# A change to a kernel

A Trainium2 kernel in Tile. Each change is traced through the code before it is run; then its result is given, and at the end why.

## The inputs

From the reference program:

~~~python
D_MODEL = 1024
BATCH = 1
SEQ = 128
DEPTH = 2
DEC_BATCH = 1
DEC_SEQ = 256
PAST_LEN = 128
GRID_W = 64
N_EVEN = (DEPTH + 1) // 2
N_ODD = DEPTH // 2
MLA_HEADS = 8
Q_LORA = 384
KV_LORA = 256
QK_NOPE = 64
QK_ROPE = 32
V_HEAD = 64
CONV_CH = 512
CONV_W = 31
CONV_PAD = CONV_W // 2
GQA_HEADS = 16
GQA_KV_HEADS = 4
GQA_HEAD_DIM = 64
D_FF = 2816
MACARON = 0.5
N_MOD = 9
Q_BLOCK = 128
ROPE_BASE = 10000.0
EPS = 1e-6
IN_A = Q_LORA + KV_LORA + QK_ROPE + 2 * CONV_CH
MIX_A = MLA_HEADS * V_HEAD + CONV_CH
IN_C = (GQA_HEADS + 2 * GQA_KV_HEADS) * GQA_HEAD_DIM
MIX_C = GQA_HEADS * GQA_HEAD_DIM
kernel_name = 'hybrid_mla_conformer_gqa_diffusion_step'
~~~

The reference program's inputs, by name, type and shape:

~~~text
x_prompt: float32 [1, 128, 1024]
x_sample: float32 [1, 256, 1024]
cache_mla_ckv: float32 [1, 1, 128, 256]
cache_mla_krope: float32 [1, 1, 128, 32]
cache_gqa_k: float32 [1, 1, 128, 4, 64]
cache_gqa_v: float32 [1, 1, 128, 4, 64]
c: float32 [1, 1024]
c_ctx: float32 [1024]
g_ff1: float32 [2, 1024]
w_ff1_in: float32 [2, 1024, 5632]
w_ff1_out: float32 [2, 2816, 1024]
g_mix: float32 [2, 1024]
g_ff2: float32 [2, 1024]
w_ff2_in: float32 [2, 1024, 5632]
w_ff2_out: float32 [2, 2816, 1024]
w_mod: float32 [2, 1024, 9216]
b_mod: float32 [2, 9216]
w_in_a: float32 [1, 1024, 1696]
g_q_lora: float32 [1, 384]
w_q_up: float32 [1, 384, 768]
g_kv_lora: float32 [1, 256]
w_kv_up: float32 [1, 256, 1024]
w_dw: float32 [1, 31, 512]
b_dw: float32 [1, 512]
g_conv_ln: float32 [1, 512]
b_conv_ln: float32 [1, 512]
w_out_a: float32 [1, 1024, 1024]
w_in_c: float32 [1, 1024, 1536]
g_q_head: float32 [1, 64]
g_k_head: float32 [1, 64]
w_out_c: float32 [1, 1024, 1024]
g_final: float32 [1024]
~~~

## The kernel

This version passes the check below. Parts that the changes do not touch are left out, as marked.

~~~python
from collections import deque
import concourse.bass as bass
import concourse.tile as tile
from concourse import mybir
F32 = mybir.dt.float32
F32R = mybir.dt.float32r
BF16 = mybir.dt.bfloat16
I32 = mybir.dt.int32
AF = mybir.ActivationFunctionType
ALU = mybir.AluOpType
AX = mybir.AxisListType
PSUM = bass.MemoryType.PSUM
P = 128
D = 1024
ND = D // P
DFF = 2816
NF = DFF // P
NH = NF // 2
T = 384
TL = 256
TC = T - TL
TB = T + 2
UN = 2048
EPS = 1e-6
NRAW = 3
NRAWM = 2
BG1 = 4
BG2 = 8
PN = 2
NPC = 1
EV = 0
PB = (4, 2, 2)
ORD = (0, 1, 2, 3, 4, 5, 6)
FPOS = (4, 3, 2, 1)
NP_A = 0
NP_FFN = 512
NP_MIX = 1024
SEG = ((0, TL, 0), (TL, T, 1))
# ... lines 39 to 46 stand in the diff
class Step:
# ... lines 48 to 58 stand in the diff
    def run(self):
        nc, tc, a = self.nc, self.tc, self.a
        with tc.tile_pool(name="const", bufs=1) as const, \
                tc.tile_pool(name="raw", bufs=NRAW) as rawp, \
                tc.tile_pool(name="split", bufs=2) as splitp, \
                tc.tile_pool(name="tmp", bufs=2) as tmp, \
                tc.tile_pool(name="pmm", bufs=PB[0], space=PSUM) as pmm, \
                tc.tile_pool(name="ptr", bufs=PB[1], space=PSUM) as ptr, \
                tc.tile_pool(name="pax", bufs=PB[2], space=PSUM) as pax:
            self.const, self.rawp, self.splitp, self.tmp = const, rawp, splitp, tmp
            self.pmm, self.ptr, self.pax = pmm, ptr, pax
            self.body()
    def ps_mm(self):
        return self.pmm.tile([P, 512], F32, tag="mm", name="ps_mm")
    def ps_tr(self):
        return self.ptr.tile([P, 512], F32, tag="tr", name="ps_tr")
    def ps_ax(self):
        return self.pax.tile([P, 512], F32, tag="ax", name="ps_ax")
    def tb(self, tag, cols=T, bufs=None, dt=F32):
        return self.tmp.tile([P, cols], dt, tag=tag, name=tag, bufs=bufs)
    def setup(self):
        nc, a, const = self.nc, self.a, self.const
        c = lambda shape, name, dt=F32: const.tile(shape, dt, tag=name, name=name)
        self.vec = c([P, NV], "vec")
        self.cst = c([P, NK], "cst")
        self.X = c([P, ND, T], "X")
        self.Hh = c([P, ND, TB], "Hh", F32R)
        self.Hl = c([P, ND, TB], "Hl", F32R)
        self.R = c([P, T], "R")
        self.ssq = c([P, T], "ssq")
        self.epad = c([P, ND, 32], "epad")
        nc.scalar.dma_start(out=self.vec, in_=a["vec"])
        nc.scalar.dma_start(out=self.cst, in_=a["cst"])
        nc.vector.memset(self.epad, 0.0)
        self.hsel = self.cst[:, K_HSEL:K_HSEL + 2]
        self.one = self.cst[:, K_COL:K_COL + 1]
        self.ident = self.cst[:, K_ID:K_ID + P]
        self.ones = self.cst[:, K_ONE:K_ONE + P]
        nc.scalar.activation(self.epad[:, :, 0:2],
                             self.vec[:, V_C:V_C + 2 * ND].rearrange("p (k c) -> p k c", c=2), AF.Silu)
    def load_e(self):
        self.eb = self.ffnp.tile([P, 2, D], F32, tag="eb", name="eb")
        self.nc.scalar.dma_start(out=self.eb, in_=self.a["cc"].unsqueeze(0).to_broadcast([P, 2, D]))
        self.nc.scalar.activation(self.eb, self.eb, AF.Silu)
# ... lines 103 to 109 stand in the diff
            units = rings[r]
            while loaded[r] < min(n, len(units)):
                s = units[loaded[r]]
                pool = self.rawp if r == "raw" else self.ffnp
# ... lines 114 to 122 stand in the diff
            s.lo = self.splitp.tile([P, UN], F32R, tag="lo", name="wlo")
            n = s.cols
            self.nc.scalar.copy(s.hi[:, :n], s.raw[:, :n])
            m = n - self.npool * n // UN
            for eng, c0, c1 in ((self.nc.gpsimd, m, n), (self.nc.vector, 0, m)):
                if c1 > c0:
                    eng.tensor_tensor(out=s.lo[:, c0:c1], in0=s.raw[:, c0:c1],
                                      in1=s.hi[:, c0:c1].bitcast(F32), op=ALU.subtract)
            done_split.add(id(s))
        consumed = set()
        def retire():
# ... lines 134 to 140 stand in the diff
            for x in steps[i:]:
                if x.ap is not None and x.split:
                    if id(x) not in done_split:
                        if x.raw is None:
                            break
                        split(x)
                        consumed.add(id(x))
                        retire()
                    want += 1
                    if want == 2:
                        break
            if prev is not None and prev.post:
                prev.post()
            if s.mm:
                s.mm(s)
            while self.mid:
# ... lines 157 to 163 stand in the diff
            prev = s
        if prev is not None and prev.post:
            prev.post()
        while self.later:
            due, self.later = self.later, []
            for f in due:
                f()
    def pop_mid(self):
        if self.mid:
            self.mid.pop(0)()
    def pop_bg(self, n):
        for _ in range(n):
# ... lines 176 to 180 left out
            self.bg.insert(1, q) if len(self.bg) else self.bg.append(q)
    def mm3(self, out, hi, lo, rh, rl, start, stop):
        mm = self.nc.tensor.matmul
        mm(out, lhsT=lo, rhs=rh, start=start, stop=False)
        mm(out, lhsT=hi, rhs=rl, start=False, stop=False)
        mm(out, lhsT=hi, rhs=rh, start=False, stop=stop)
    def mod_steps(self, l, v):
        nc = self.nc
        st = {}
        def mm_u(u):
            def mm(s):
                if u == 0:
                    st["ps"] = self.ps_ax()
                ps = st["ps"]
                for kk in range(2):
                    for j in range(4):
                        nc.tensor.matmul(ps[32 * j:32 * j + 32, 0:256],
                                         lhsT=self.epad[:, 2 * u + kk, :],
                                         rhs=s.raw[:, kk * D + 256 * j:kk * D + 256 * j + 256],
                                         start=(u == 0 and kk == 0), stop=(u == 3 and kk == 1),
                                         tile_position=(0, 32 * j))
            return mm
        def post():
            sb = self.tb("g")[:, 0:256]
            nc.scalar.copy(sb, st["ps"][:, 0:256])
            def fin():
                ps = self.ps_ax()
                for h in range(2):
                    nc.tensor.matmul(ps[:, 8 * h:8 * h + 8], lhsT=sb[:, P * h:P * h + P],
                                     rhs=self.cst[:, K_MSEL:K_MSEL + 8], start=True, stop=True)
                m = self.const.tile([P, ND, 2], F32, tag=f"mod{l}_{v}", name=f"mod{l}_{v}")
                o = V_BMOD + (l * 9 + v) * ND
                b = self.vec[:, o:o + ND].rearrange("p (j h) -> p h j", h=2).unsqueeze(3)
                nc.vector.tensor_tensor(out=m.rearrange("p (j h) c -> p h j c", h=2),
                                        in0=ps[:, 0:16].rearrange("p (h j c) -> p h j c", h=2, c=2),
# ... lines 216 to 227 stand in the diff
                for d in range(2):
                    for c in range(2):
                        out = raw[:, d]
                        if c == 0:
                            out = self.ffnp.tile([P, D], BF16, tag="junk", name="junk")
                        nc.vector.scalar_tensor_tensor(out=out, in0=raw[:, d], scalar=1.0, in1=self.eb[:, c],
                                                       op0=ALU.mult, op1=ALU.mult,
                                                       accum_out=st["m"][:, 2 * u + d, c:c + 1])
            return go
        def post():
            m = st["m"]
            o = V_BMOD + (l * 9 + v) * ND
            nc.vector.tensor_tensor(out=m, in0=m, in1=self.vec[:, o:o + ND].unsqueeze(2).to_broadcast([P, ND, 2]),
                                    op=ALU.add)
            self.mod_finish(l, v, m)
        return [Step(self.a["wmt"][l, v, u], UN, False, unit(u), post if u == 3 else None, "rawm") for u in range(4)]
    def mod_finish(self, l, v, m):
        nc = self.nc
        if v in (SC1, SCM, SC2):
            g = {SC1: V_GF1, SCM: V_GMIX, SC2: V_GF2}[v] + l * ND
            nc.vector.scalar_tensor_tensor(
                out=m, in0=m, scalar=1.0,
                in1=self.vec[:, g:g + ND].unsqueeze(2).to_broadcast([P, ND, 2]),
                op0=ALU.add, op1=ALU.mult)
# ... lines 252 to 270 stand in the diff
        if d == 0:
            nc.scalar.activation(self.ssq, self.X[:, d, :], AF.Square)
        else:
            sq = self.tb("sq", 399)[:, :T]
            nc.scalar.activation(sq, self.X[:, d, :], AF.Square)
            nc.gpsimd.tensor_tensor(out=self.ssq, in0=self.ssq, in1=sq, op=ALU.add)
    def sum_r(self):
        ps = self.ps_ax()
        for t in range(3):
            self.nc.tensor.matmul(ps[:, t:t + 1], lhsT=self.ssq[:, t * P:t * P + P], rhs=self.one, start=True, stop=True)
        r = self.tb("r3", 3)
        self.rsqrt(r, ps[:, 0:3], 3, 1.0 / D)
        self.spread(self.R, r)
    def spread(self, out, r):
        ps = self.ps_ax()
        g = r.shape[1] // 3
        n = P // g
        for t in range(3):
            for i in range(g):
                kw = {"tile_position": (0, n * i)} if g > 1 else {}
                self.nc.tensor.matmul(ps[n * i:n * i + n, t * P:t * P + P],
                                      lhsT=r[:, g * t + i:g * t + i + 1].to_broadcast([P, n]), rhs=self.ident,
                                      start=True, stop=True, **kw)
        self.nc.scalar.copy(out, ps[:, :T])
    def rsqrt(self, out, src, n, scale):
        ve = self.nc.vector
        v, w = self.tb("rsv", 16)[:, :n], self.tb("rsw", 16)[:, :n]
        ve.tensor_scalar(out=v, in0=src, scalar1=scale, scalar2=EPS, op0=ALU.mult, op1=ALU.add)
        ve.tensor_scalar(out=out.bitcast(I32), in0=v.bitcast(I32), scalar1=-0.5, scalar2=float(0x5F3759DF),
                         op0=ALU.mult, op1=ALU.add)
        for _ in range(3):
            ve.tensor_tensor(out=w, in0=out, in1=out, op=ALU.mult)
            ve.scalar_tensor_tensor(out=w, in0=w, scalar=-0.5, in1=v, op0=ALU.mult, op1=ALU.mult)
            ve.scalar_tensor_tensor(out=out, in0=w, scalar=1.5, in1=out, op0=ALU.add, op1=ALU.mult)
    def resid(self, d, ps, gate, nxt):
        nc = self.nc
        for s0, s1, c in SEG:
            nc.vector.scalar_tensor_tensor(
# ... lines 309 to 315 stand in the diff
    def ffn(self, l, which, fill_in, fill_out, nxt, before=()):
        nc = self.nc
        wi, wo = self.a["wi"][l, which], self.a["wo"][l, which]
        gkey = (l, (G1, G2)[which])
# ... lines 320 to 341 stand in the diff
                    nc.vector.tensor_copy(ba, pa[:, T:TB])
                    ta = self.tb("ta")
                    nc.vector.tensor_tensor(out=ta, in0=pa[:, :T], in1=self.R, op=ALU.mult)
                    sa = self.tb("sa")
                    for s0, s1, c in SEG:
                        nc.scalar.activation(sa[:, s0:s1], ta[:, s0:s1], AF.Silu, bias=ba[:, c:c + 1])
                    bb = self.tb("bb", 2)
                    nc.vector.tensor_copy(bb, pb[:, T:TB])
                    t2 = self.tb("t2")
                    nc.vector.tensor_tensor(out=t2, in0=pb[:, :T], in1=self.R, op=ALU.mult)
                    g = self.tb("g")
                    for s0, s1, c in SEG:
                        nc.vector.scalar_tensor_tensor(
                            out=g[:, s0:s1], in0=t2[:, s0:s1], scalar=bb[:, c:c + 1], in1=sa[:, s0:s1],
# ... lines 356 to 362 stand in the diff
                        st["p"] = self.ps_mm()
                    hi = s.hi[:, :NH * P].rearrange("p (k m) -> p k m", m=P)
                    lo = s.lo[:, :NH * P].rearrange("p (k m) -> p k m", m=P)
                    for k in range(NH):
                        f = h * NH + k
                        self.mm3(st["p"][:, :T], hi[:, k], lo[:, k], Gh[:, f], Gl[:, f], f == 0, f == NF - 1)
                def post():
                    self.resid(d, st["p"], self.mods[gkey], nxt)
                return Step(wo[d, h], NH * P, True, mm, post if h else None)
            fill = deque(fill_in)
# ... lines 373 to 378 stand in the diff
            steps.extend(fill)
            fill = deque(fill_out)
            n, m = len(fill), 0
            for d in range(ND):
                st = {}
                for h in range(2):
                    steps.append(out_step(d, h, st))
                    while fill and m < (2 * d + h + 1) * n / (2 * ND - 2):
                        steps.append(fill.popleft())
                        m += 1
            steps.extend(fill)
            self.stream(steps)
    def in_unit(self, ap, posts):
        st = {}
        def mm(s):
            ps = [self.ps_mm() for _ in posts]
            st["p"] = ps
            hi = s.hi.rearrange("p (a k m) -> p a k m", a=2, m=P)
            lo = s.lo.rearrange("p (a k m) -> p a k m", a=2, m=P)
            for k in range(ND):
                for i, p in enumerate(ps):
                    self.mm3(p[:, :TB], hi[:, i, k], lo[:, i, k], self.Hh[:, k], self.Hl[:, k],
                             k == 0, k == ND - 1)
                if k == 4:
                    self.pop_mid()
        def post():
            for f, p in zip(posts, st["p"]):
                f(p)
        return Step(ap, UN, True, mm, post)
    def norm_in(self, ps, out):
        nc = self.nc
        b = self.tb("ba", 2)
        nc.vector.tensor_copy(b, ps[:, T:TB])
        t = self.tb("ta")
        nc.vector.tensor_tensor(out=t, in0=ps[:, :T], in1=self.R, op=ALU.mult)
        for s0, s1, c in SEG:
# ... lines 415 to 425 left out
    def attention(self, pool, heads, MXh, MXl, pairs):
        nc = self.nc
        S = {}
# ... lines 429 to 434 left out
                    kw = {"tile_position": (rows.start, 0)} if pairs else {}
# ... lines 436 to 439 left out
        def softmax(h):
            s0, s1 = S.pop(h)
            sc, nsc = heads[h][4], heads[h][5]
# ... lines 443 to 464 left out
        def pv(hs):
            pts = []
            for h in hs:
# ... lines 468 to 470 left out
                ta, tb = self.ps_tr(), self.ps_tr()
# ... lines 472 to 500 left out
    def out_steps(self, w, MXh, MXl, gate, nxt):
        steps = []
        def step(u):
            st = {}
            def mm(s):
                hi = s.hi.rearrange("p (a k m) -> p a k m", a=2, m=P)
                lo = s.lo.rearrange("p (a k m) -> p a k m", a=2, m=P)
                st["p"] = [self.ps_mm(), self.ps_mm()]
                for k in range(ND):
                    for i, p in enumerate(st["p"]):
                        self.mm3(p[:, :T], hi[:, i, k], lo[:, i, k], MXh[:, k], MXl[:, k], k == 0, k == ND - 1)
            def post():
                for i, p in enumerate(st["p"]):
                    self.resid(2 * u + i, p, gate(), nxt)
            return Step(w[u], UN, True, mm, post)
        return [step(u) for u in range(ND // 2)]
    def mixer_a(self, l, fill, nxt):
        nc, a, tc = self.nc, self.a, self.tc
        with tc.tile_pool(name="ma", bufs=1, reuse_waits="tile") as mp:
# ... lines 520 to 526 left out
            with tc.tile_pool(name="map", bufs=1, reuse_waits="tile") as pp:
# ... lines 528 to 541 left out
                def p_cq(i):
                    def f(ps):
# ... lines 544 to 552 left out
                        if i == 2:
                            def sums():
# ... lines 555 to 560 left out
                                sc = float(96) ** -0.5
# ... lines 562 to 567 left out
                    def f(ps):
                        self.norm_in(ps, cat[:, i, P:512])
                        sq = pp.tile([P, T], F32, tag="sqk", name="sqk", bufs=2)
                        nc.scalar.activation(sq, cat[:, i, P:512], AF.Square)
                        kvs.append(sq)
                        if i == 1:
                            self.later.append(ckv_norm)
# ... lines 575 to 598 left out
                    def f(ps):
                        b = self.tb("ba", 2)
                        nc.vector.tensor_copy(b, ps[:, T:TB])
                        t = self.tb("ta")
                        nc.vector.tensor_tensor(out=t, in0=ps[:, :T], in1=self.R, op=ALU.mult)
                        ua[j] = (t, b)
# ... lines 605 to 607 left out
                    def f(ps):
                        b = self.tb("bb", 2)
                        nc.vector.tensor_copy(b, ps[:, T:TB])
                        t = self.tb("t2")
                        nc.vector.tensor_tensor(out=t, in0=ps[:, :T], in1=self.R, op=ALU.mult)
                        g = self.tb("sa")
                        for s0, s1, c in SEG:
                            nc.scalar.activation(g[:, s0:s1], t[:, s0:s1], AF.Sigmoid, bias=b[:, c:c + 1])
                        at, ab = ua[j]
                        for (s0, s1, c), o in zip(SEG, (15, 286)):
                            nc.vector.scalar_tensor_tensor(out=ub[j][:, o:o + s1 - s0], in0=at[:, s0:s1],
                                                           scalar=ab[:, c:c + 1], in1=g[:, s0:s1],
                                                           op0=ALU.add, op1=ALU.mult)
                        taps(j)
# ... lines 622 to 642 left out
                def q_step(u):
                    st = {}
                    def mm(s):
                        hi = s.hi[:, :1536].rearrange("p (h k m) -> p h k m", h=4, m=P)
                        lo = s.lo[:, :1536].rearrange("p (h k m) -> p h k m", h=4, m=P)
                        st["p"] = []
                        for h in range(4):
                            p = self.ps_mm()
                            st["p"].append(p)
                            for k in range(3):
                                self.mm3(p[:, :T], hi[:, h, k], lo[:, h, k], cqh[:, k], cql[:, k], k == 0, k == 2)
                    def post():
                        for h, p in enumerate(st["p"]):
                            nc.vector.tensor_tensor(out=qT[4 * u + h], in0=p[:, :T], in1=ropeq[:, h % 2], op=ALU.mult)
                    return Step(a["wqu"][u], 1536, True, mm, post)
                def kv_step():
                    st = {}
                    def mm(s):
                        hi = s.hi.rearrange("p (k m) -> p k m", k=2)
# ... lines 662 to 681 left out
                def bg(s):
                    post = s.post
                    def f():
                        if post:
                            post()
                        self.pop_bg(BG1)
                    s.post = f
                    return s
                steps = [self.in_unit(w[j], [p_ua(j), p_ub(j)]) for j in range(4)]
# ... lines 691 to 693 left out
                steps = [steps[i] for i in ORD]
# ... lines 695 to 702 left out
            with tc.tile_pool(name="maa", bufs=1, reuse_waits="tile") as ap:
# ... lines 704 to 750 left out
    def mixer_c(self, l, fill, nxt):
        nc, a, tc = self.nc, self.a, self.tc
        with tc.tile_pool(name="mc", bufs=1, reuse_waits="tile") as mp:
# ... lines 754 to 758 left out
            sc = [t1([P, 6], f"sc{i}") for i in range(8)]
# ... lines 760 to 771 left out
            st = {}
# ... lines 773 to 794 left out
                def f(ps):
                    vb = mp.tile([P, T], F32, tag="vb", name="vb", bufs=2)
                    self.norm_in(ps, vb)
                    nc.scalar.dma_start(out=a["o_gv"][i], in_=vb[:, TL:T])
                    def tr():
                        p = self.ps_tr()
                        for t in range(3):
                            nc.tensor.transpose(p[:, t * P:t * P + P], vb[:, t * P:t * P + P], self.ident)
                        nc.vector.tensor_copy(Vt[:, 1:4, i * P:i * P + P],
                                              p[:, 0:T].rearrange("p (a b) -> p a b", b=P))
                    self.later.append(tr)
                return f
            def p_q(i):
                def f(ps):
                    qb = mp.tile([P, T], F32, tag="qb", name="qb", bufs=2)
                    self.norm_in(ps, qb)
                    sq = mp.tile([P, T], F32, tag="sqq", name="sqq", bufs=3)
                    nc.scalar.activation(sq, qb, AF.Square)
                    self.rope(qb[:, :TL], ropeq[:, 0], ropeq[:, 1], SWAP16, qT[i][:, :TL], mp)
                    nc.scalar.activation(qT[i][:, TL:T], qb[:, TL:T], AF.Copy, scale=gq)
                    def sums():
                        ps = self.ps_ax()
                        p = ps[:, 0:6].rearrange("p (h t) -> p h t", t=3)
                        for t in range(3):
                            nc.tensor.matmul(p[:, :, t], lhsT=sq[:, t * P:t * P + P],
                                             rhs=self.hsel, start=True, stop=True)
                        self.rsqrt(sc[i], ps[:, 0:6], 6, 1.0 / 64)
                        nc.vector.tensor_scalar(out=nsc[i], in0=sc[i], scalar1=-0.125, scalar2=None, op0=ALU.mult)
                        nc.vector.tensor_scalar(out=sc[i], in0=sc[i], scalar1=0.125, scalar2=None, op0=ALU.mult)
                    self.later.append(sums)
                return f
            posts = [p_k(0), p_k(1), p_v(0), p_v(1)] + [p_q(i) for i in range(8)]
            steps = []
            fill = list(fill)
            for u in range(6):
                steps.append(self.in_unit(a["wic"][u], posts[2 * u:2 * u + 2]))
                if fill:
                    steps.append(fill.pop(0))
            self.stream(steps + fill)
            heads = []
            for i in range(8):
                for h in range(2):
                    kv = 2 * (i % 2) + h
                    V = lambda kt, kv=kv: Vt[:, kt, 64 * kv:64 * kv + 64]
                    heads.append((qT[i], kT[i % 2], slice(64 * h, 64 * h + 64), V, sc[i][:, 3 * h:3 * h + 3],
                                  nsc[i][:, 3 * h:3 * h + 3], i, h))
            self.attention(mp, heads, MXh, MXl, True)
            self.stream(self.out_steps(a["woc"], MXh, MXl, lambda: self.mods[l, GM], nxt))
# ... lines 843 to 860 stand in the diff
        self.ffn(0, 1, W(0, G2) + W(1, SC1, SH1), W(1, G1, SCM), (1, SH1, SC1))
        self.ffn(1, 0, W(1, SHM, GM, SC2), W(1, SH2), (1, SHM, SCM))
        self.npool = NP_MIX
        self.mixer_c(1, M(1, G2), (1, SH2, SC2))
        self.npool = NP_FFN
        self.ffn(1, 1, [], [], None)
        while self.mid:
            self.mid.pop(0)()
        for d in range(ND):
            y = self.tb("ta")
            nc.vector.scalar_tensor_tensor(out=y, in0=self.X[:, d], scalar=self.v(V_GFIN + d), in1=self.R,
                                           op0=ALU.mult, op1=ALU.mult)
            nc.sync.dma_start(out=a["y"][d], in_=y)
_OUTS = {"y": (ND, P, T), "o_ckv": (2, P, TC), "o_kr": (32, TC), "o_gk": (2, P, TC), "o_gv": (2, P, TC)}
def _rope_tables(np, dim, n=TL, width=64):
# ... lines 876 to 878 left out
    pos = (np.repeat(np.arange(n // width), width), np.tile(np.arange(width), n // width))
    cos, sin = np.zeros((dim, n), np.float32), np.zeros((dim, n), np.float32)
    for r in range(dim):
        ang = pos[r // half].astype(np.float32) * inv[r % q].astype(np.float32)
        cos[r] = np.cos(ang)
        sin[r] = np.sin(ang) * (-1 if r % half < q else 1)
    return cos, sin
def _layout(np, i):
    f = lambda x: np.ascontiguousarray(x, dtype=np.float32)
    i = {k: np.asarray(v) for k, v in i.items()}
    tok = np.concatenate([i["x_sample"][0], i["x_prompt"][0]], 0)
    out = {"x": f(tok.T.reshape(ND, P, T).transpose(1, 0, 2))}
    wi = np.stack([i["w_ff1_in"], i["w_ff2_in"]], 1)
    out["wi"] = f(wi.reshape(2, 2, ND, P, 2, NF, P).transpose(0, 1, 5, 3, 4, 2, 6)).reshape(2, 2, NF, P, UN)
# ... lines 893 to 900 stand in the diff
    col = lambda x: f(x).reshape(-1, P).T
    vec = np.zeros((P, NV), np.float32)
    for l in range(2):
        vec[:, V_GF1 + 8 * l:][:, :8] = col(i["g_ff1"][l])
        vec[:, V_GMIX + 8 * l:][:, :8] = col(i["g_mix"][l])
        vec[:, V_GF2 + 8 * l:][:, :8] = col(i["g_ff2"][l])
        vec[:, V_BMOD + 72 * l:][:, :72] = col(i["b_mod"][l])
    vec[:, V_GFIN:][:, :8] = col(i["g_final"])
    vec[:, V_C:V_C + 16:2] = col(i["c"][0])
    vec[:, V_C + 1:V_C + 16:2] = col(i["c_ctx"])
    vec[:, V_GQL:][:, :3] = col(i["g_q_lora"][0])
    vec[:, V_GKVL:][:, :2] = col(i["g_kv_lora"][0])
    vec[:, V_BDW:][:, :4] = col(i["b_dw"][0])
    vec[:, V_GLN:][:, :4] = col(i["g_conv_ln"][0])
    vec[:, V_BLN:][:, :4] = col(i["b_conv_ln"][0])
    vec[:, V_WDW:][:, :124] = i["w_dw"][0].reshape(31, 4, P).transpose(2, 1, 0).reshape(P, 124)
    vec[:, V_GQH] = np.concatenate([i["g_q_head"][0]] * 2)
    vec[:, V_GKH] = np.concatenate([i["g_k_head"][0]] * 2)
    out["vec"] = vec
    cst = np.zeros((P, NK), np.float32)
    cst[:, K_ID:K_ID + P] = np.eye(P)
    cst[:, K_ONE:K_ONE + P] = 1.0 / D
    cst[:64, K_HSEL] = cst[64:, K_HSEL + 1] = 1.0
# ... lines 924 to 930 stand in the diff
    rq = np.ones((P, 2, T), np.float32)
    for par, r, w in ((0, 64, 96), (1, 32, 0)):
        rq[r:r + 32, par, :TL], rq[w:w + 32, par, :TL], rq[w:w + 32, par, TL:] = ca, sa, 0.0
    out["ropeaq"] = rq
    cc, sc = _rope_tables(np, 64)
    out["ropec"] = f(np.stack([np.concatenate([cc, cc]), np.concatenate([sc, sc])], 1))
    tiles = lambda w: f(w.reshape(-1, P, w.shape[1] // P, P).transpose(2, 1, 0, 3))
    w = i["w_in_a"][0]
    kr = np.concatenate([w[:, 640:672]] * 4, 1)
    u = w[:, 672:].reshape(D, 2, 4, P).transpose(0, 2, 1, 3).reshape(D, 1024)
    w = tiles(np.concatenate([u, w[:, 384:640], kr, w[:, :384]], 1))
    out["wia"] = f(w.reshape(7, 2, P, D).transpose(0, 2, 1, 3)).reshape(7, P, UN)
    w = i["w_q_up"][0].reshape(384, 8, 96)
# ... lines 944 to 950 left out
    out["wqu"] = f(wq.reshape(3, P, 2, 4, P).transpose(2, 1, 3, 0, 4)).reshape(2, P, 1536)
    w = i["w_kv_up"][0].reshape(2, P, 8, 2, 64)
    out["wkvu"] = f(w.transpose(1, 0, 3, 2, 4)).reshape(P, UN)
    pair = lambda w: f(tiles(w).reshape(-1, 2, P, D).transpose(0, 2, 1, 3)).reshape(-1, P, UN)
# ... lines 955 to 957 left out
    q = w[:, :1024].reshape(D, 16, 64)[:, order].reshape(D, 1024)
    out["wic"] = pair(np.concatenate([w[:, 1024:], q], 1))
    out["woc"] = pair(i["w_out_c"][0].reshape(16, 64, D)[order].reshape(D, D))
    out["cckv"] = f(i["cache_mla_ckv"][0, 0].T.reshape(2, P, P).transpose(1, 0, 2))
    out["ckr"] = f(np.concatenate([i["cache_mla_krope"][0, 0].T] * 4))
    out["cgk"] = f(i["cache_gqa_k"][0, 0].reshape(P, 256).T).reshape(2, P, P)
    out["cgv"] = f(i["cache_gqa_v"][0, 0].reshape(P, 256))
    return out
def kernel(**inputs):
    import numpy as np
    import concourse.bacc as bacc
    from concourse.bass_utils import run_bass_kernel_spmd
    arrays = _layout(np, inputs)
    nc = bacc.Bacc("TRN2", target_bir_lowering=False, num_devices=1)
    aps = {k: nc.dram_tensor(k, v.shape, F32, kind="ExternalInput").ap() for k, v in arrays.items()}
    for k, s in _OUTS.items():
        aps[k] = nc.dram_tensor(k, s, F32, kind="ExternalOutput").ap()
    with tile.TileContext(nc) as tc:
        Trunk(nc, tc, aps).run()
    r = run_bass_kernel_spmd(nc, [arrays], core_ids=[0]).results[0]
    y = np.asarray(r["y"]).reshape(D, T).T
    return (np.ascontiguousarray(y[None, TL:]), np.ascontiguousarray(y[None, :TL]),
            np.ascontiguousarray(np.asarray(r["o_ckv"]).reshape(256, TC).T)[None, None],
            np.ascontiguousarray(np.asarray(r["o_kr"]).T)[None, None],
            np.ascontiguousarray(np.asarray(r["o_gk"]).reshape(256, TC).T).reshape(1, 1, TC, 4, 64),
            np.ascontiguousarray(np.asarray(r["o_gv"]).reshape(256, TC).T).reshape(1, 1, TC, 4, 64))
~~~

## The check

Each version is built for the chip and then run in the instruction-level simulator with its race detector on. The run must end, and the outputs must be finite and agree with the reference within bounds. A version can fail by a data race, a semaphore race, a deadlock, NaN or inf, wrong values, a read of memory that it has not written, or a refusal by the build. The simulator fills memory that was never written with NaN and refuses most reads of bytes that still belong to an earlier tile. Tile gives a tile its slot at its first write; tiles of one tag take their slots in the order in which the code first writes them, while other ready work may be reordered; a deadlock over slots is found when the kernel is built.

## Change 1, to the kernel above

~~~diff
--- before.py
+++ after.py
@@ -39,8 +39,8 @@
 V_GF1, V_GMIX, V_GF2, V_GFIN, V_BMOD, V_C = 0, 16, 32, 48, 56, 200
 V_GQL, V_GKVL, V_BDW, V_GLN, V_BLN, V_WDW, V_GQH, V_GKH = 216, 219, 221, 225, 229, 233, 357, 358
 NV = 359
-K_ID, K_ONE, K_HSEL, K_COL, K_MSEL = 0, 128, 256, 258, 259
-NK = 267
+K_ID, K_ONE, K_HSEL, K_COL, K_MSEL, K_GSUM = 0, 128, 256, 258, 259, 267
+NK = 269
 SH1, SC1, G1, SHM, SCM, GM, SH2, SC2, G2 = range(9)
 SWAP8 = [(i // 16) * 16 + (i % 16 + 8) % 16 for i in range(32)]
 SWAP16 = [(i + 16) % 32 for i in range(32)]
@@ -48,11 +48,14 @@
     def __init__(self, ap=None, cols=0, split=True, mm=None, post=None, ring="raw"):
         self.ap, self.cols, self.split, self.mm, self.post, self.ring = ap, cols, split, mm, post, ring
         self.raw = self.hi = self.lo = None
+        self.pos = 1000
+        self.then = None
 class Trunk:
     def __init__(self, nc, tc, a):
         self.nc, self.tc, self.a = nc, tc, a
         self.mods = {}
         self.npool = 0
+        self.early = []
         self.later = []
         self.mid = []
         self.bg = []
@@ -103,7 +106,8 @@
     def v(self, off, n=1):
         return self.vec[:, off:off + n]
     def stream(self, steps):
-        rings = {r: [s for s in steps if s.ap is not None and s.ring == r] for r in ("raw", "rawm")}
+        rings = {r: sorted([s for s in steps if s.ap is not None and s.ring == r], key=lambda s: s.pos)
+                 for r in ("raw", "rawm")}
         depth = {"raw": NRAW, "rawm": NRAWM}
         loaded = {r: 0 for r in rings}
         def dma(r, n):
@@ -114,9 +118,12 @@
                 s.raw = pool.tile([P, UN], F32, tag=r, name=r, bufs=depth[r])
                 self.nc.sync.dma_start(out=s.raw[:, :s.cols], in_=s.ap)
                 loaded[r] += 1
+                if s.then:
+                    s.then()
         used = {r: 0 for r in rings}
-        for r in rings:
-            dma(r, depth[r])
+        i = 0
+        first = min([k for k, s in enumerate(steps) if s.ring == "rawm"], default=0)
+        dma("raw", NRAW)
         done_split = set()
         def split(s):
             s.hi = self.splitp.tile([P, UN], F32R, tag="hi", name="whi")
@@ -134,7 +141,8 @@
             for r, units in rings.items():
                 while used[r] < len(units) and id(units[used[r]]) in consumed:
                     used[r] += 1
-                dma(r, used[r] + depth[r])
+                if r == "raw" or i + 4 >= first:
+                    dma(r, used[r] + depth[r])
         prev = None
         for i, s in enumerate(steps):
             want = 0
@@ -157,7 +165,7 @@
                 self.mid.pop(0)()
             if s.ap is not None and not s.split:
                 consumed.add(id(s))
-                retire()
+            retire()
             due, self.later = self.later, []
             for f in due:
                 f()
@@ -216,12 +224,57 @@
                                         in1=b.to_broadcast([P, 2, 4, 2]), op=ALU.add)
                 self.mod_finish(l, v, m)
             self.later.append(fin)
-        return [Step(self.a["wm"][[(0, SC1), (0, SH1), (0, SH2), (1, G2)].index((l, v)), u], UN, False, mm_u(u), post if u == 3 else None) for u in range(4)]
+        return [Step(self.a["wm"][[(0, SH2), (1, G2)].index((l, v)), u], UN, False, mm_u(u), post if u == 3 else None) for u in range(4)]
+    def start_steps(self):
+        nc = self.nc
+        m = self.const.tile([P, ND, 2, 2], F32, tag="mstart", name="mstart")
+        def step(d):
+            st = {}
+            def mm(s):
+                ps = st["ps"] = self.ps_ax()
+                for kk in range(2):
+                    for j in range(4):
+                        k = 2 * j + kk
+                        nc.tensor.matmul(ps[32 * j:32 * j + 32, 0:256], lhsT=self.epad[:, k, :],
+                                         rhs=s.raw[:, k * 256:k * 256 + 256], start=(kk == 0), stop=(kk == 1),
+                                         tile_position=(0, 32 * j))
+            def post():
+                sb = self.tb("g")[:, 0:256]
+                nc.scalar.copy(sb, st["ps"][:, 0:256])
+                def fin():
+                    ps = self.ps_ax()
+                    for h in range(2):
+                        nc.tensor.matmul(ps[:, 2 * h:2 * h + 2], lhsT=sb[:, P * h:P * h + P],
+                                         rhs=self.cst[:, K_GSUM:K_GSUM + 2], start=True, stop=True)
+                    b = self.vec[:, V_BMOD:V_BMOD + 2 * ND].rearrange("p (v d) -> p d v", v=2)[:, d].unsqueeze(2)
+                    nc.vector.tensor_tensor(out=m[:, d], in0=ps[:, 0:4].rearrange("p (v c) -> p v c", v=2),
+                                            in1=b.to_broadcast([P, 2, 2]), op=ALU.add)
+                    nc.vector.tensor_scalar(out=m[:, d, SC1], in0=m[:, d, SC1], scalar1=1.0,
+                                            scalar2=self.v(V_GF1 + d), op0=ALU.add, op1=ALU.mult)
+                    self.make_h(d, m[:, d, SH1], m[:, d, SC1])
+                    if d == 5:
+                        self.mid.append(self.sum_r)
+                    for f in self.early:
+                        if f.hi is not None:
+                            f.upto(f, d + 1)
+                self.later.append(fin)
+            s = Step(self.a["wm0"][d], UN, False, mm, post)
+            s.pos = 2 * d
+            if d < 4:
+                s.then = lambda: load_x(2 * d)
+            return s
+        def load_x(d):
+            nc.sync.dma_start(out=self.X[:, d:d + 2], in_=self.a["x"][:, d:d + 2])
+            for i in range(2):
+                self.square(d + i)
+        return [step(d) for d in range(ND)] + [Step()]
     def mod_ve_steps(self, l, v):
         nc = self.nc
         st = {}
         def unit(u):
             def go(s):
+                if self.eb is None:
+                    self.load_e()
                 if u == 0:
                     st["m"] = self.const.tile([P, ND, 2], F32, tag=f"mod{l}_{v}", name=f"mod{l}_{v}")
                 raw = s.raw.rearrange("p (d k) -> p d k", d=2)
@@ -252,19 +305,16 @@
         elif v in (G1, G2):
             nc.vector.tensor_scalar(out=m, in0=m, scalar1=0.5, scalar2=None, op0=ALU.mult)
         self.mods[l, v] = m
-    def make_h(self, d, l, sh, sc):
-        nc = self.nc
-        gm = self.mods[l, sc]
-        if d == 0:
-            s = self.mods[l, sh]
-            nc.scalar.copy(self.Hh[:, :, T:TB], s)
-            nc.vector.tensor_tensor(out=self.Hl[:, :, T:TB], in0=s,
-                                    in1=self.Hh[:, :, T:TB].bitcast(F32), op=ALU.subtract)
+    def make_h(self, d, sh, gm):
+        nc = self.nc
+        nc.scalar.copy(self.Hh[:, d, T:TB], sh)
+        nc.vector.tensor_tensor(out=self.Hl[:, d, T:TB], in0=sh, in1=self.Hh[:, d, T:TB].bitcast(F32),
+                                op=ALU.subtract)
         for s0, s1, c in SEG:
-            nc.scalar.activation(self.Hh[:, d, s0:s1], self.X[:, d, s0:s1], AF.Copy, scale=gm[:, d, c:c + 1])
+            nc.scalar.activation(self.Hh[:, d, s0:s1], self.X[:, d, s0:s1], AF.Copy, scale=gm[:, c:c + 1])
         for s0, s1, c in SEG:
             nc.vector.scalar_tensor_tensor(
-                out=self.Hl[:, d, s0:s1], in0=self.X[:, d, s0:s1], scalar=gm[:, d, c:c + 1],
+                out=self.Hl[:, d, s0:s1], in0=self.X[:, d, s0:s1], scalar=gm[:, c:c + 1],
                 in1=self.Hh[:, d, s0:s1].bitcast(F32), op0=ALU.mult, op1=ALU.subtract)
     def square(self, d):
         nc = self.nc
@@ -309,7 +359,8 @@
                 out=self.X[:, d, s0:s1], in0=ps[:, s0:s1], scalar=gate[:, d, c:c + 1],
                 in1=self.X[:, d, s0:s1], op0=ALU.mult, op1=ALU.add)
         if nxt is not None:
-            self.make_h(d, *nxt)
+            l, sh, sc = nxt
+            self.make_h(d, self.mods[l, sh][:, d], self.mods[l, sc][:, d])
         self.square(d)
         if d == ND - 1:
             self.mid.append(self.sum_r)
@@ -320,22 +371,24 @@
         steps = list(before)
         with self.tc.tile_pool(name=f"ffn{l}{which}", bufs=1, reuse_waits="tile") as fp:
             self.ffnp = fp
-            self.load_e()
+            self.eb = None
             Gh = fp.tile([P, NF, T], F32R, tag="Gh", name="Gh")
             Gl = fp.tile([P, NF, T], F32R, tag="Gl", name="Gl")
             def in_step(f):
                 st = {}
-                def mm(s):
-                    pa, pb = self.ps_mm(), self.ps_mm()
-                    st["p"] = (pa, pb)
+                def upto(s, n):
+                    if "p" not in st:
+                        st["p"] = (self.ps_mm(), self.ps_mm())
+                        st["k"] = 0
                     hi = s.hi.rearrange("p (a k m) -> p a k m", a=2, m=P)
                     lo = s.lo.rearrange("p (a k m) -> p a k m", a=2, m=P)
-                    for k in range(ND):
-                        for i, p in enumerate((pa, pb)):
+                    for k in range(st["k"], n):
+                        for i, p in enumerate(st["p"]):
                             self.mm3(p[:, :TB], hi[:, i, k], lo[:, i, k], self.Hh[:, k], self.Hl[:, k],
                                      k == 0, k == ND - 1)
                         if k == 4:
                             self.pop_mid()
+                    st["k"] = n
                 def post():
                     pa, pb = st["p"]
                     ba = self.tb("ba", 2)
@@ -356,7 +409,9 @@
                             op0=ALU.add, op1=ALU.mult)
                     nc.scalar.copy(Gh[:, f], g)
                     nc.vector.tensor_tensor(out=Gl[:, f], in0=g, in1=Gh[:, f].bitcast(F32), op=ALU.subtract)
-                return Step(wi[f], UN, True, mm, post)
+                step = Step(wi[f], UN, True, lambda s: upto(s, ND), post)
+                step.upto = upto
+                return step
             def out_step(d, h, st):
                 def mm(s):
                     if h == 0:
@@ -373,6 +428,9 @@
             n, m = len(fill), 0
             for f in range(NF):
                 steps.append(in_step(f))
+                if before and f < 2:
+                    steps[-1].pos = 2 * f + 1
+                    self.early.append(steps[-1])
                 while fill and m < (f + 1) * n / (NF - 3):
                     steps.append(fill.popleft())
                     m += 1
@@ -843,18 +901,12 @@
     def body(self):
         nc, a = self.nc, self.a
         self.setup()
-        nc.sync.dma_start(out=self.X, in_=a["x"])
         M = lambda l, *vs: [s for v in vs for s in self.mod_steps(l, v)]
         W = lambda l, *vs: [s for v in vs for s in self.mod_ve_steps(l, v)]
         for d in range(ND):
             self.square(d)
-        def h0(s):
-            self.sum_r()
-            for d in range(ND):
-                self.make_h(d, 0, SH1, SC1)
-        first = M(0, SC1, SH1) + [Step(), Step(), Step(mm=h0)]
-        self.npool = NP_FFN
-        self.ffn(0, 0, W(0, G1, SCM, SHM), W(0, GM, SC2), (0, SHM, SCM), first)
+        self.sum_r()
+        self.ffn(0, 0, W(0, G1, SCM, SHM), W(0, GM, SC2), (0, SHM, SCM), self.start_steps())
         self.npool = NP_MIX
         self.mixer_a(0, M(0, SH2), (0, SH2, SC2))
         self.npool = NP_FFN
@@ -893,8 +945,10 @@
     wo = np.stack([i["w_ff1_out"], i["w_ff2_out"]], 1)
     out["wo"] = f(wo.reshape(2, 2, 2, NH, P, ND, P).transpose(0, 1, 5, 2, 4, 3, 6)).reshape(2, 2, ND, 2, P, NH * P)
     wm = i["w_mod"].reshape(2, 4, 2, P, 9, D)
-    pe = [(0, SC1), (0, SH1), (0, SH2), (1, G2)]
+    pe = [(0, SH2), (1, G2)]
     out["wm"] = f(np.stack([wm[l, :, :, :, v].transpose(0, 2, 1, 3).reshape(4, P, UN) for l, v in pe]))
+    wm = i["w_mod"][0, :, :2 * D].reshape(ND, P, 2, ND, P)
+    out["wm0"] = f(wm.transpose(3, 1, 0, 2, 4)).reshape(ND, P, UN)
     wm = i["w_mod"].reshape(2, D, 9, 4, 2, P)
     out["wmt"] = f(wm.transpose(0, 2, 3, 5, 4, 1)).reshape(2, 9, 4, P, UN)
     out["cc"] = f(np.stack([i["c"][0], i["c_ctx"]]))
@@ -924,7 +978,7 @@
     cst[:, K_COL] = 1.0
     for j in range(4):
         for c in range(2):
-            cst[32 * j + c, K_MSEL + 2 * j + c] = 1.0
+            cst[32 * j + c, K_MSEL + 2 * j + c] = cst[32 * j + c, K_GSUM + c] = 1.0
     out["cst"] = cst
     ca, sa = _rope_tables(np, 32)
     out["ropea"] = f(np.stack([np.concatenate([ca] * 4), np.concatenate([sa] * 4)], 1))
~~~

### Trace

1. The diff, hunk by hunk.
 - Constants: `K_GSUM = 267` and `NK = 269` widen `cst` by two columns.
 - `Step` gains `pos` and `then`; `Trunk` gains `early`.
 - `stream`: each ring is sorted by `pos`, `then` runs after a unit's DMA, "rawm" preloading is delayed, and `retire()` runs after every step. Tags "raw" (3 slots) and "rawm" (2).
 - `mod_steps`: the `wm` index list shrinks to two entries. New `start_steps` touches `mstart`, tag "ax", tag "g", `Hh`, `Hl`, `X` and `ssq`.
 - `mod_ve_steps`: lazy `load_e`.
 - `make_h`: takes per-`d` slices and writes the shift columns `T:TB` per `d`.
 - `resid`: passes slices to `make_h`.
 - `ffn`: `in_step` gains an incremental `upto`; two steps get `pos` 1 and 3 and join `early`.
 - `body`: the load of `X`, `h0` and `first` go; `self.sum_r()` and `self.start_steps()` come.
 - `_layout`: `wm` shrinks, `wm0` is added, and `K_GSUM` columns are filled.

2. Constants. `K_MSEL` is 259 and eight columns wide, so 267 is the next free column; `K_GSUM + c` reaches 268, inside `NK = 269`. Rows `32*j + c` hold 1.0 in column `K_GSUM + c`, so the matmul sums the four 32-row strips per `c`. `cst` is zeroed first. This closes.

3. Ring order in the first `stream`. The raw units sort as s0(0), f0(1), s1(2), f1(3), s2(4), s3(6), and so on to s7(14), then the rest at 1000. `dma("raw", 3)` loads s0, f0, s1. Trip i=0: the lookahead finds f0 with `raw` set and splits it; f1 has `x.raw is None`, so it breaks. s0 runs, is consumed, and `retire` sees s0 and f0 consumed: `used` = 2, so f1 and s2 are loaded. Trip i=1: f0 counts as one, f1 is split and makes two, then it breaks. s1 runs; `used` = 4, loading up to six units. Each slot is reused only after its reader has been written in the code. `used` cannot stall on a later-indexed unit, because f0 and f1 are consumed before s1 is done.

4. Could `fin` call `upto` on a step that has no `hi`? `post` of s0 runs in trip i=1 and appends `fin` to `later`; `fin` runs at that trip's end. By then f0 and f1 are both split. `if f.hi is not None` guards the other case. `upto(f, 1)` takes two "mm" tiles per step, four in all, and `PB[0]` = 4. Each accumulation group has its own bank, so `k == 0` starts do not clear another group. After s7 the fin calls `upto(f, 8)`; later `mm` runs `range(8, 8)`, which is empty, with `st["k"]` at 8. The trailing `Step()` gives s7's `post` and `fin` a trip before f0's `mm`. This closes.

5. Split slots. Tags "hi" and "lo" have two buffers, held by f0 and f1 for the whole start phase. No third split is attempted, since `want` reaches 2 at f1. Tag "ax" has two slots: `st["ps"]` is read by the copy in `post`, and the `fin` tile by the addition. No circular wait shows.

6. The new matmuls. `lhsT=self.epad[:, k, :]` is 128 by 32 and writes `ps[32*j:32*j+32, 0:256]` at column tile `32*j`; quadrants differ per `j`, so the `start` of one leaves the others' written-bits alone, as the Trainium skill's PSUM page states for bank by quadrant. With `wm0` transposed to (ND, P, 2·D/…): source axes are k, p, v, d, m; `transpose(3, 1, 0, 2, 4)` gives d, p, k, v, m, so `k * 256` selects v and m. `fin` puts v at column `2*h`, c inside, matching `"p (v c) -> p v c"`. `V_BMOD + v*8 + d` matches `v=2`. Values close.

7. `make_h` from `fin`: `m[:, d, SH1]` and `m[:, d, SC1]` are [P, 2], with `SH1, SC1 = 0, 1` inside the size-2 axis. The bias addition writes `m[:, d]` before both reads. `scalar2=self.v(V_GF1 + d)` is a [P, 1] pointer. Legal operands on VectorE.

8. Is `X` loaded for `make_h(d)`? `then` on s0 to s3 calls `load_x(2 * d)`, with `d` the parameter of `step`, so pairs 0-1, 2-3, 4-5, 6-7. s0 and s1 are loaded before trip 0, s2 after trip 0, s3 after trip 1. `fin` of d=0 runs in trip 1 and d=6 in trip 7. All columns are written before those reads. `load_x` also calls `self.square(d + i)`, which builds `ssq` in order 0 to 7, and `sum_r` is queued at d=5, after all eight. This part closes and shows that squares and `sum_r` are already provided by the streamed path.

9. The body, as it reads after the hunk: `self.setup()`, then the two lambdas, then the context lines `for d in range(ND):` / `self.square(d)`, then `+ self.sum_r()`, then `self.ffn(...)`. The line `nc.sync.dma_start(out=self.X, in_=a["x"])` is removed, while the square loop is context and stays. Who writes `X` before that loop? `setup` does `self.X = c([P, ND, T], "X")`, an allocation only; it writes `vec`, `cst` and `epad`, and nothing into `X`. `start_steps()` is evaluated only as an argument of the later `ffn` call, and even there `load_x` runs only when `stream` calls `s.then()`.

10. Hence the first trip, `square(0)`, emits `nc.scalar.activation(self.ssq, self.X[:, 0, :], AF.Square)` with no earlier write to `X` in code order. Could scheduling move `load_x`'s DMA in front? It is a later write to bytes that an earlier instruction reads, so the tracked dependency is write-after-read: the DMA waits for the square. `X` has bufs=1 in `const`; its slot is given at its first write, which has not come. So the read is of a tile with no written bytes, on every schedule.

11. If it were run on regardless, the memory would hold NaN: `ssq` takes NaN for d=0, the GpSimd additions keep it, and `sum_r` puts it into `R`. Later, `load_x(0)` writes `ssq` anew through the `d == 0` branch and the second `sum_r` rewrites `R`, so the NaN would be replaced before f0's `post` uses `R`. The final numbers might survive, but the unwritten read comes first.

12. Remaining places. `eb` is set to None per `ffn` and loaded at the first "rawm" unit before its use; `self.ffnp` is the current pool. The "rawm" DMA starts once `i + 4 >= first`, before the step at `first`. `resid` calls `make_h` with `nxt` slices [P, 2]; the removed `d == 0` branch is replaced by per-`d` writes covering all eight. `wm` keeps (0, SH2) and (1, G2), the two pairs that the printed calls of `M` use.

13. Weighing. The streamed start phase holds in slots, values and order. The leftover loop in `body` reads all eight chunks of `X` before anything has written them, with certainty and as the first use of `X`. NaN on the way is the consequence if the read is not itself refused. The forecast is a read of never-written memory.

Verdict before the run: it reads memory that it has not written, or goes out of bounds (chance of passing: 3 in 100).

### Result

The version read memory that it had not written, or went out of bounds.

~~~text
RuntimeError: Attempt to read data for sbuf tensor X_78 (id: 8) accessed memory that's uninitialized
~~~

## Why change 1 failed

Another version passed the same check. Against the failing version (the hunks that bear on the fault; 9 others are left out):

~~~diff
--- before.py
+++ after.py
@@ -903,15 +917,13 @@
         self.setup()
         M = lambda l, *vs: [s for v in vs for s in self.mod_steps(l, v)]
         W = lambda l, *vs: [s for v in vs for s in self.mod_ve_steps(l, v)]
-        for d in range(ND):
-            self.square(d)
-        self.sum_r()
-        self.ffn(0, 0, W(0, G1, SCM, SHM), W(0, GM, SC2), (0, SHM, SCM), self.start_steps())
+        self.npool = NP_FFN
+        self.ffn(0, 0, W(0, G1, SCM, SHM), W(0, GM, SC2, G2), (0, SHM, SCM), self.start_steps())
         self.npool = NP_MIX
         self.mixer_a(0, M(0, SH2), (0, SH2, SC2))
         self.npool = NP_FFN
-        self.ffn(0, 1, W(0, G2) + W(1, SC1, SH1), W(1, G1, SCM), (1, SH1, SC1))
-        self.ffn(1, 0, W(1, SHM, GM, SC2), W(1, SH2), (1, SHM, SCM))
+        self.ffn(0, 1, W(1, SC1, SH1), W(1, G1, SCM, SHM), (1, SH1, SC1))
+        self.ffn(1, 0, W(1, GM), W(1, SC2, SH2), (1, SHM, SCM))
         self.npool = NP_MIX
         self.mixer_c(1, M(1, G2), (1, SH2, SC2))
         self.npool = NP_FFN
~~~

The fault is in `body`. Change 1 deletes `nc.sync.dma_start(out=self.X, in_=a["x"])` but keeps `for d in range(ND):` / `self.square(d)` as context and adds `self.sum_r()` after it. `setup` only allocates `X`. The new loads, `load_x` inside `start_steps`, run when `stream` calls `s.then()`, which is later in the code. So `square(0)` emits `nc.scalar.activation(self.ssq, self.X[:, d, :], AF.Square)` before any write to `X`. The later DMA then follows that read as a write-after-read and cannot move ahead of it. The message names `X_78`, "uninitialized". The deciding rule is the check's refusal of a read of memory the kernel has not written.

In the passing kernel the removed DMA stood before the same loop and protected it.

The repair's `body` hunk removes the loop and the `self.sum_r()`. This is a cure: the streamed path already squares each chunk after its load and queues `sum_r` at `d == 5`.

On a chip, by the code, the read would return stale bytes. `load_x(0)` then restarts `ssq` through the `d == 0` branch, and the second `sum_r` rewrites `R` before f0's `post` reads it. The outputs would likely be unharmed, so only the checker objects (not run).

The trace in hindsight. Steps 9 and 10 decided it: the loop left in `body` reads `X` while its loads come later through `s.then()`. The message names the same tensor.

Step 3 is false in one count. It says "`used` = 4, loading up to six units", but `dma(r, used[r] + depth[r])` with `NRAW = 3` gives 4 + 3 = 7: s0, f0, s1, f1, s2, s3, s4. The closing of that step does not depend on it.

Step 11 rightly saw that the stale `ssq` and `R` would be overwritten before use. The result settles that the unwritten read is refused first. The build came before the run and found no deadlock over slots, as step 5 says. The run does not test the rest of the streamed start phase of steps 4 to 8, since it stopped at the read.

To carry over. When a change moves a tile's load into a callback that runs later, list every reader of that tile left in context lines and check that each still comes after a write in code order.
